# A change to a kernel

A Trainium2 kernel in Tile. Each change is traced through the code before it is run; then its result is given, and at the end why.

## The inputs

From the reference program:

~~~python
D_MODEL = 2048
BATCH = 1
SEQ = 256
DEPTH = 1
GRID_W = 64
CTX_LEN = 256
NORM_EPS = 1e-6
RW_HEADS = 16
RW_HEAD_DIM = 64
RW_WIDTH = RW_HEADS * RW_HEAD_DIM
RW_DECAY_RANK = 96
RW_ICLR_RANK = 96
RW_GATE_RANK = 64
RW_GN_EPS = 64e-5
RW_COLS = 3 * RW_WIDTH + 2 * RW_DECAY_RANK + 2 * RW_ICLR_RANK + RW_GATE_RANK
RW_SPLITS = (RW_WIDTH, 2 * RW_WIDTH, 3 * RW_WIDTH, 3 * RW_WIDTH + 2 * RW_DECAY_RANK,
             3 * RW_WIDTH + 2 * RW_DECAY_RANK + 2 * RW_ICLR_RANK)
GDN_HEADS = 8
GDN_HEAD_DIM = 128
GDN_WIDTH = GDN_HEADS * GDN_HEAD_DIM
GDN_CONV = 5
GDN_CHUNK = 64
GDN_CONV_COLS = 3 * GDN_WIDTH
GDN_AB_COLS = 4 * GDN_HEADS
GATE_COLS = 2 * D_MODEL
IN_SPLITS = (RW_COLS, RW_COLS + GDN_CONV_COLS, RW_COLS + GDN_CONV_COLS + GDN_WIDTH,
             RW_COLS + GDN_CONV_COLS + GDN_WIDTH + GDN_AB_COLS)
N_IN = IN_SPLITS[-1] + GATE_COLS
FFN_HIDDEN = -(-8 * D_MODEL // (3 * 256)) * 256
kernel_name = 'hybrid_rwkv7_gdn_dit_block'
~~~

The reference program's inputs, by name, type and shape:

~~~text
x: float32 [1, 256, 2048]
c: float32 [1, 2048]
ctx: float32 [1, 256, 2048]
c_ctx: float32 [2048]
w_ada: float32 [1, 2048, 12288]
b_ada: float32 [1, 12288]
norm1_w: float32 [1, 2048]
w_in: float32 [1, 2048, 11744]
rw_mu: float32 [1, 3520]
rw_w0: float32 [1, 2, 1024]
rw_w2: float32 [1, 2, 96, 1024]
rw_a0: float32 [1, 2, 1024]
rw_a2: float32 [1, 2, 96, 1024]
rw_g2: float32 [1, 64, 1024]
rw_k_k: float32 [1, 1024]
rw_k_a: float32 [1, 1024]
rw_r_k: float32 [1, 16, 64]
rw_ln_w: float32 [1, 1024]
rw_ln_b: float32 [1, 1024]
gdn_conv_w: float32 [1, 5, 3072]
gdn_a_log: float32 [1, 2, 8]
gdn_dt_bias: float32 [1, 2, 8]
gdn_norm_w: float32 [1, 128]
merge_p_a: float32 [1, 1024, 2048]
merge_p_b: float32 [1, 1024, 2048]
w_out: float32 [1, 2048, 2048]
norm2_w: float32 [1, 2048]
ffn_w_gate_up: float32 [1, 2048, 11264]
ffn_w_down: float32 [1, 5632, 2048]
final_norm_w: float32 [2048]
~~~

## The kernel

This version passes the check below. Parts that the changes do not touch are left out, as marked.

~~~python
import itertools
from contextlib import ExitStack
import numpy as np
import concourse.bacc as bacc
import concourse.bass as bass
import concourse.tile as tile
from concourse import mybir
from concourse.bass_utils import run_bass_kernel_spmd
F32 = mybir.dt.float32
F32R = mybir.dt.float32r
AF = mybir.ActivationFunctionType
ALU = mybir.AluOpType
PSUM = bass.MemoryType.PSUM
DRAM = bass.MemoryType.DRAM
P = 128
D = 2048
KT = D // P
T = 256
HID = 5632
NH = HID // P
NPAIR = 8
NGH = 8
DECAY = 0.6065306597126334
NHELD, NB = 10, 10
GATES_A, GATES_B = ((36,0,0,0,0,0,0,0),(0,0,0,0,0,4,0,0))
LAT = dict(dma=3.1, v=1.0, s=1.0, hop=dict(e=0.215, v=0.135, s=0.15, g=0.1), slack=0.1, own=0.09, grp=32, crank=-1, cg=4, into=0.14, back=0.2, cross=0.14, stay=0.0, gpace=1.6)
LNEXP = "natural_log_exp_and_others"
SIGM = "sigmoid_and_others"
UNIT = 64 * 64 + 64
FIRST = 11.0
_C = {}
# ... lines 32 to 37 left out
NC_COLS = _n
NR_COLS = 512
_P = {}
# ... lines 41 to 46 left out
NP_COLS = _n
def const_array():
    c = np.zeros((P, NC_COLS), np.float32)
    def put(name, a):
        lo, hi = _C[name]
        c[:, lo:hi] = np.asarray(a, np.float32).reshape(P, hi - lo)
# ... lines 53 to 60 left out
    same = (i % 16)[:, None] == np.arange(16)[None]
# ... lines 62 to 68 left out
    put("q2", (i[:, None] % 2) == np.arange(2)[None])
    put("eps", np.full((P, 1), 1e-6))
    put("gneps", np.full((P, 1), 64e-5))
    return c
class Places:
    def __init__(self, pool, arena, *tags):
        self.pool, self.slots, at = pool, {}, 0
        for tag, n, bufs in tags:
            self.slots[tag] = itertools.cycle([arena[:, at + n * i:at + n * i + n] for i in range(bufs)])
            at += n * bufs
    def tile(self, shape, dtype, tag=None, name=None, bufs=1):
        tag = tag or name
        if tag not in self.slots:
            return self.pool.tile(shape, dtype, tag=tag, name=name, bufs=bufs)
        t = next(self.slots[tag])[:, :int(np.prod(shape[1:]))]
        ax = "abcd"[:len(shape) - 1]
        return t.rearrange(f"p ({' '.join(ax)}) -> p {' '.join(ax)}", **dict(zip(ax, shape[1:])))
class Op:
    def __init__(self, lane, cost, call, mode=None, base=None):
        self.lane, self.cost, self.call, self.mode, self.base = lane, cost, call, mode, base
class Lane:
    def __init__(self, engine, fixed, each, own, hop):
        self.engine, self.fixed, self.each, self.own, self.hop, self.base = engine, fixed, each, own, hop + LAT["slack"], None
    def product(self, out, a):
        n, rows, m = int(np.prod(out.shape[1:])), a[0].shape[0], int(np.prod(a[0].shape[1:]))
        if a[0].dtype == F32R and n == T:
            return 0.1145, "full"
        if a[0].dtype == F32R:
            return 0.0065 + 0.000443 * n, "full"
        if rows >= 96 and m == P:
            return max(0.219, 0.012 + n * 4 / 2400), "full"
        mode = (rows, m)
        if rows < 64:
            return 0.0165, mode
        if rows == 64:
            return (0.064 if n > 64 else 0.048) if m < P else 0.02 + n * 4 / 2400, mode
        return (0.06 if m < 64 else 0.058), mode
# ... lines 106 to 120 left out
    def __getattr__(self, name):
        def op(out, *a, **k):
# ... lines 123 to 127 left out
            if name == "transpose" and len(a) == 2:
                cost, mode = 0.109, "full"
            elif name == "matmul":
                cost, mode = self.product(out, a)
# ... lines 132 to 136 left out
    def __init__(self, queue):
        self.queue, self.free = queue, 0.0
    def __call__(self, out, src, slow=1.0):
        self.queue.dma_start(out, src)
        cost = int(np.prod(out.shape)) * 4 / 360e3 * slow
        self.free = max(self.free, weave.now) + cost
        return self.free + LAT["dma"] - weave.now
class Banks:
    def __init__(self, pool, tag, n):
        self.pool, self.tag, self.free = pool, tag, [0.0] * n
    def tile(self):
        return self.pool.tile([P, 512], F32, tag=self.tag, name=self.tag)
class Ring(Banks):
    def __init__(self, tiles):
        self.tiles, self.free = list(tiles), [0.0] * len(tiles)
    def tile(self):
        return self.tiles.pop(0)
    def put(self, *tiles):
        self.tiles += tiles
        self.free += [weave.cur.shown()] * len(tiles)
class Piece:
    def __init__(self, rank, gen, now):
        self.rank, self.gen, self.end, self.lane, self.seen, self.want = rank, gen, now, None, now, None
    def at(self, lane):
        if self.lane is None:
            return max(self.end, self.seen)
        return max(self.end + (lane.own if lane is self.lane else self.lane.hop), self.seen)
    def shown(self):
        return max(self.end + (self.lane.hop if self.lane else 0.0), self.seen)
class Weave:
    def __init__(self):
        self.work, self.free, self.done, self.now, self.mode, self.cur, self.idle = [], {}, {}, 0.0, "full", None, True
    def add(self, rank, gen, at=None):
        now, cur = self.now, self.cur
        w = Piece(rank, gen, now if at is None else at)
        self.work.append(w)
        self.step(w, None)
        self.now, self.cur = now, cur
# ... lines 175 to 189 left out
    def there(self, w):
        x = w.want
        if isinstance(x, tuple) and isinstance(x[0], Banks):
            return len(x[0].free) >= len(x)
        return bool(x.free) if isinstance(x, Banks) else x in self.done
    def take(self, w):
        x = w.want
        w.want = None
        if isinstance(x, tuple) and isinstance(x[0], Banks):
            w.seen = max([w.seen] + [b.free.pop(0) for b in x])
            return [b.tile() for b in x]
        if isinstance(x, Banks):
            w.seen = max(w.seen, x.free.pop(0))
            return x.tile()
        w.seen = max(w.seen, self.done[x])
    def ready(self, *name):
        self.done[name] = self.cur.shown()
    def release(self, banks):
        banks.free.append(self.cur.shown())
    def turn(self, mode):
        return 0.0 if mode == self.mode else LAT["back"] if mode == "full" else LAT["into"] if self.mode == "full" else LAT["cross"]
    def run(self):
        while self.work:
# ... lines 213 to 216 left out
            for w in self.work:
# ... lines 218 to 221 left out
                elif isinstance(w.want, list):
                    lane = w.want[0].lane
                    start = max(self.free.get(lane, 0.0), w.at(lane))
                    if lane is self.tensor and self.mode != "full" and w.want[0].mode == "full":
                        start += LAT["stay"]
                    key = (start, w.rank)
# ... lines 228 to 243 left out
            if lane is self.tensor:
                ops, rest = ops[:LAT['grp']], ops[LAT['grp']:]
                if self.mode == "full" and ops[0].mode == "full" and start > self.free.get(lane, 0.0) + 0.02:
                    cost += 0.1
            w.want = rest or None
# ... lines 249 to 263 left out
def emit(ctx: ExitStack, tc, A, out, dbg=None):
    nc = tc.nc
    V, S, G, Q = nc.vector, nc.scalar, nc.gpsimd, nc.sync
    E = nc.tensor
    global weave
    weave = Weave()
# ... lines 270 to 274 left out
    cst = ent(tc.tile_pool(name="cst", bufs=1))
    wp = ent(tc.tile_pool(name="wp", bufs=2))
    rpad = ent(tc.tile_pool(name="rpad", bufs=1, side="right")).tile([P, 8], F32, name="rpad")
    pmm = ent(tc.tile_pool(name="pmm", bufs=3, space=PSUM))
    pa = ent(tc.tile_pool(name="pa", bufs=2, space=PSUM))
    pi = ent(tc.tile_pool(name="pi", bufs=1, space=PSUM))
    psq = ent(tc.tile_pool(name="psq", bufs=2, space=PSUM))
    dpool = ent(tc.tile_pool(name="dpool", bufs=1, space=DRAM))
    C = cst.tile([P, NC_COLS - NR_COLS], F32, name="C")
    Q.dma_start(C, A["consts"][:, :NC_COLS - NR_COLS])
    CR = cst.tile([P, NR_COLS], F32R, name="CR")
    PR = cst.tile([P, NP_COLS], F32, name="PR")
    Q.dma_start(PR, A["prm"])
    def c_(name):
        return C[:, _C[name][0]:_C[name][1]]
    def p_(name, i=None, rows=P):
        lo, hi = _P[name]
        if i is None:
            return PR[:rows, lo:hi]
        return PR[:rows, lo + i:lo + i + 1]
    ident, bd64 = c_("ident"), c_("bd64")
    onesr = CR[:, :P]
# ... lines 297 to 303 left out
    eps, gneps = c_("eps"), c_("gneps")
    mmb, pab, pib, psb = Banks(pmm, "mm", 3), Banks(pa, "pa", 2), Banks(pi, "pi", 1), Banks(psq, "s", 2)
    def pst(pool, tag, shape=None):
        return pool.tile([P, 512], F32, tag=tag, name=tag)
    mod = cst.tile([P, 96], F32, name="mod")
    NMU = 29
    om = cst.tile([P, NMU], F32, name="om")
    mq = cst.tile([P, NMU, 4], F32, name="mq")
    mc = cst.tile([P, NMU, 2], F32, name="mc")
# ... lines 313 to 318 left out
    omka = cst.tile([P, 8], F32, name="omka")
    V.tensor_scalar(omka, p_("ka"), -1.0, 1.0, ALU.mult, ALU.add)
    scanm = cst.tile([P, 512], mybir.dt.bfloat16, name="scanm")
    V.memset(scanm, 1.0)
    V.memset(scanm.rearrange("p (c t) -> p c t", t=64)[:, :, 0:1], 0.0)
    lpad = cst.tile([P, 24], F32, name="lpad")
# ... lines 325 to 328 left out
    def load_w(src, M, nk, kchunk=8, ks=0, into=None):
# ... lines 330 to 332 left out
        for k0, k1 in zip([ks] + ends, ends):
            n = k1 - k0
            if into is None:
                raw = wpool[0].tile([P, 8, P], F32, tag="wraw", name="wraw", bufs=wbufs[0])
                hi = wpool[0].tile([P, 8, P], F32R, tag="whi", name="whi", bufs=wbufs[1])
                lo = wpool[0].tile([P, 8, P], F32R, tag="wlo", name="wlo", bufs=wbufs[2])
            else:
                raw = into[2].tile([P, 8, P], F32, tag="wr", name="wr")
# ... lines 341 to 351 left out
    def gemm(ps, wt, X, n, first=True, last=True):
        Xh, Xl = X
        for i, (k, hi, lo) in enumerate(wt):
            E.matmul(ps, hi, Xh[:, k, :n], start=first and i == 0, stop=False)
            E.matmul(ps, hi, Xl[:, k, :n], start=False, stop=False)
            E.matmul(ps, lo, Xh[:, k, :n], start=False, stop=last and i == len(wt) - 1)
    def split(hi, lo, src):
        S.copy(hi, src)
        V.tensor_sub(lo, src, hi.bitcast(F32))
    hx_ctx = ExitStack()
    hx = hx_ctx.enter_context(tc.tile_pool(name="hx", bufs=1, side="right", reuse_waits="tile"))
    HX, HC = (tuple(hx.tile([P, KT, T], F32R, tag=a + b, name="h" + a + b) for b in "hl") for a in "xc")
    H2 = tuple(zip(HX, HC))
    def rms_scale(pool, parts, n, name):
        ps = pst(pa, "pa")
        for i, sq in enumerate(parts):
            E.matmul(ps[:, :n], ones, sq, start=i == 0, stop=i == len(parts) - 1)
        r = pool.tile([P, n], F32, tag=name, name=name)
        S.activation(r, ps[:, :n], AF.Ln, bias=eps, scale=1.0 / D)
        S.activation(r, r, AF.Exp, scale=-0.5)
        return r
    def square_sum(pool, src, acc, first):
        sq = pool.tile([P, T], F32, tag="sq", name="sq", bufs=3)
        S.activation(acc if first else sq, src, AF.Square)
        return sq
    ck = cst.tile([P, KT, 2], F32, name="ck")
    Q.dma_start(ck, A["ck"])
    S.activation(ck, ck, AF.Silu)
    crow = dpool.tile([D], F32, name="crow")
    scr = [dpool.tile([2 * 8 * 2 * UNIT], F32, name=f"scr{i}") for i in range(2)]
    tscr = [dpool.tile([2 * 8 * 2 * UNIT], F32, name=f"tscr{i}") for i in range(2)]
    NE = 8
    with tc.tile_pool(name="p0", bufs=1) as p0, \
            tc.manual_schedule(engines={mybir.EngineType.PE, mybir.EngineType.DVE, mybir.EngineType.Activation,
                                        mybir.EngineType.SP}):
        zero = p0.tile([P, 130], F32, name="zero")
        G.memset(zero, 0.0)
        cr = p0.tile([P, NR_COLS], F32, name="cr")
        Q.dma_start(cr, A["consts"][:, NC_COLS - NR_COLS:])
        S.copy(CR, cr)
        modc = p0.tile([P, 32], F32, name="modc")
        c16 = p0.tile([16, P], F32, name="c16")
        Q.dma_start(c16, A["cvec"].rearrange("(k p) -> k p", p=P))
        S.activation(c16, c16, AF.Silu)
        xt = p0.tile([P, KT, T], F32, name="xt")
        ct = p0.tile([P, KT, T], F32, name="ct")
        ckr = p0.tile([P, KT, 2, 16], F32, name="ckr")
        low = [pst(pi, "pi"), pst(pmm, "mm"), pst(psq, "s"), pst(psq, "s"), pst(pmm, "mm"), pst(pa, "pa")]
        LOWS = ((0, P, 512), (P, P, 512), (2 * P, P, 512), (3 * P, 96, 512), (480, P, 512), (608, P, T))
        NL = 736
        aws, lws = {}, {}
        def load_ada(e, c):
            w = aws[e, c] = p0.tile([P, 4, 4, P], F32, tag="aw", name="aw", bufs=6)
            Q.dma_start(w, A["ada_first"][e, :, 4 * c:4 * c + 4])
        def load_low(e):
            lws[e] = [wp.tile([P, 8, P], F32, tag="wraw", name="wraw", bufs=3).rearrange("p k m -> p (k m)")[:, :NL]
                      for _ in range(2)]
            for k in range(2):
                Q.dma_start(lws[e][k], A["w_low"][e, :, k])
# ... lines 411 to 418 left out
        ps = pst(pa, "pa")
        for k in range(KT):
            sq = p0.tile([P, 2, T], F32, tag="sq", name="sq", bufs=2)
# ... lines 422 to 424 left out
        rs = p0.tile([P, 2, T], F32, name="rs")
# ... lines 426 to 428 left out
        s1 = p0.tile([P, 2, 16], F32, name="s1")
        def ada_part(ps, e, c):
            for i in range(4):
                k = 4 * c + i
                for g in range(4):
                    E.matmul(ps[32 * g:32 * g + 32, 0:P], ckr[:, k].rearrange("p a b -> p (a b)"), aws[e, c][:, i, g],
                             start=k == 0, stop=k == KT - 1)
        def rows_of(e, ps, between):
            rows = p0.tile([P, 2, T], F32, tag="sq", name="rows", bufs=2)[:, 0, 0:P]
            V.tensor_copy(rows, ps[:, 0:P])
            pt = pst(pa, "pa")
            E.transpose(pt[:, 0:P], rows, ident)
            for _ in between:
                pass
# ... lines 443 to 455 left out
        def low_split(e):
            res = []
            for k in range(2):
                pool = p0 if e % 2 else wp
                pair = []
                for t in ("whi", "wlo"):
                    if t == "wlo" and e == k == 0:
                        V.memset(wp.tile([P, 32], F32, tag="wpad", name="wpad", bufs=1), 0.0)
                    pair.append(pool.tile([P, 8, P] if pool is wp else [P, NL], F32R, tag=f"{t}{k}" if pool is p0 else t, name=t,
# ... lines 465 to 472 left out
        def low_products(e, w):
            for ps, (o, m, n) in zip(low, LOWS):
                for k in range(2):
                    hi, lo = (t[:, o:o + m] for t in w[k])
                    todo = [(a, w_, X) for w_, part in ((hi, 0), (hi, 1), (lo, 0)) for a, X in enumerate(H2[part][:n // T])]
                    for i, (a, w_, X) in enumerate(todo):
                        E.matmul(ps[:m, T * a:T * a + T], w_, X[:, 2 * e + k, :], start=e == k == i == 0,
                                 stop=e == NE - 1 and k == 1 and i == len(todo) - 1)
                yield
        before = None
# ... lines 483 to 502 left out
        for t in tscr:
            Q.dma_start(t.rearrange("(p a n) -> p a n", p=P, a=8), zero.unsqueeze(1).to_broadcast([P, 8, 130]))
    def shift(ps, M, j, dst, ctx_part=True):
        n = 512 if ctx_part else T
        yield s.activation(dst[:M, :n], ps[:M, :n], AF.Identity, scale=om[:M, j:j + 1])
        pg = ps[:M, 0:T].rearrange("p (r w) -> p r w", w=64)
        dg = dst[:M, 0:T].rearrange("p (r w) -> p r w", w=64)
        def add(o, i, sc):
            return v.scalar_tensor_tensor(o, i, sc, o, ALU.mult, ALU.add)
        yield add(dg[:, :, 1:64], pg[:, :, 0:63], mq[:M, j, 0:1])
        yield add(dg[:, :, 0:63], pg[:, :, 1:64], mq[:M, j, 1:2])
        yield add(dst[:M, 64:T], ps[:M, 0:T - 64], mq[:M, j, 2:3])
        yield add(dst[:M, 0:T - 64], ps[:M, 64:T], mq[:M, j, 3:4])
        if ctx_part:
            yield add(dst[:M, T + 1:512], ps[:M, T:511], mc[:M, j, 0:1])
            yield add(dst[:M, T:511], ps[:M, T + 1:512], mc[:M, j, 1:2])
    def blocks(t, n):
        a = t[0:16]
        return bass.AP(a.tensor, a.offset, [[1040, n], [64, 16], [1, 16]])
    def unit_rows(t, h, u0, nu):
        a = t[0:16]
        return bass.AP(a.tensor, a.offset + (2 * u0 + h) * UNIT, [[64, 64], [2 * UNIT, nu], [1, 64]])
    def invert(pool, Lt, parts, nu, which, full, fill, half_way=None, early=None):
        h2 = nu // 2
        sl, tl = scr[which], tscr[which]
        T0 = pool.tile([P, nu, 64], F32, tag="iv0", name="T0")
        us = (slice(0, h2), slice(h2, nu))
        flip = T0[:, us[0]]
        for h in range(2):
            r = slice(64 * h, 64 * h + 64)
            for u0, ap in parts(h, 0):
                yield v.transpose(flip[r, u0:u0 + ap.shape[1], :], ap)
            w = dq(unit_rows(sl, h, 0, h2), flip[r], 2)
            for u0, ap in parts(h, 1):
                w = dq(unit_rows(sl, h, h2 + u0, ap.shape[1]), ap, 2)
        yield w
        nb = nu * 8
        xt = pool.tile([P, 512], F32, tag="XT", name="XT")
        X, TT = (xt[:, i:i + 256].rearrange("p (a b) -> p a b", a=16) for i in (0, 256))
# ... lines 542 to 545 left out
        prod = pool.tile([P, 64], F32, tag="prod", name="prod")
# ... lines 547 to 558 left out
        Tx = pool.tile([P, nu, 64], F32, tag="ivx", name="Tx", bufs=2)
        for h in range(2):
            r = slice(64 * h, 64 * h + 64)
            dq(T0[r, us[0]], unit_rows(tl, h, 0, h2), 2)
            w = dq(Tx[r, us[1]], unit_rows(tl, h, h2, h2), 2)
        yield w
        yield v.transpose(Tx[:, us[0]], T0[:, us[0]])
        yield v.transpose(T0[:, us[1]], Tx[:, us[1]])
        def N_(h, u):
            return T0[64 * h:64 * h + 64, u, :]
        def Nt_(h, u):
            return Tx[64 * h:64 * h + 64, u, :]
        fours = [(h, u, 32 * b, slice(64 * h + 32 * b, 64 * h + 32 * b + 32)) for u in range(nu) for h in range(2) for b in range(2)]
        qm = pool.tile([P, 256], F32, tag="qm", name="Qm") if half_way else xt
        Qm = qm[:, :16 * nu].rearrange("p (u c) -> p u c", c=16)
        ps = yield pib
        pv = ps[:, 0:32 * nu].rearrange("p (k u c) -> p k u c", k=2, c=16)
        yield [e.matmul(pv[r, 0, u], Lt(h, u)[b:b + 32, b:b + 32], T0[r, u, b + 16 * (u // h2):b + 16 * (u // h2) + 16],
                        start=True, stop=True) for h, u, b, r in fours]
        for d in range(2):
            yield v.scalar_tensor_tensor(Qm[:, us[d]], pv[:, 0, us[d]], low16[:, d:d + 1],
                                         eye16[:, d].unsqueeze(1).to_broadcast([P, h2, 16]), ALU.mult, ALU.add)
        yield [e.matmul(pv[r, 1, u], Tx[r, u, b:b + 32], Qm[r, u, :], start=True, stop=True) for h, u, b, r in fours]
        for h in range(2):
            yield [(s.copy if h else v.tensor_copy)(T0[r, us[d], b + 16 * d:b + 16 * d + 16], pv[r, 1, us[d]])
                   for d in range(2) for b in (0, 32) for r in (slice(64 * h + b, 64 * h + b + 32),)]
        weave.release(pib)
        yield v.transpose(Tx, T0)
        quads = []
        for i in range(h2):
            for h in range(2):
                for d in range(2):
                    src, dst = 2 * h + d, 2 * h + 1 - d
                    quads.append((i, h, h2 * d + i, slice(32 * src, 32 * src + 32), slice(32 * dst, 32 * dst + 32),
                                  slice(32 * d, 32 * d + 32), slice(32 - 32 * d, 64 - 32 * d)))
        def out(t, d, h, ps, low):
            rows = slice(64 * h + 32 * d, 64 * h + 32 * d + 32) if low else slice(64 * h + 32 - 32 * d, 64 * h + 64 - 32 * d)
            cols = slice(32 - 32 * d, 64 - 32 * d) if low else slice(32 * d, 32 * d + 32)
            return (s.copy if h else v.tensor_copy)(t[rows, us[d], cols],
                                                    ps[rows, 0:32 * h2].rearrange("p (i c) -> p i c", c=32))
        ps = yield pib
        yield [e.matmul(ps[dst, 32 * i:32 * i + 32], Lt(h, u)[cs, cd], T0[src, u, cs], start=True, stop=True)
               for i, h, u, src, dst, cs, cd in quads]
        qo = qm[:, 128:256].rearrange("p (i c) -> p i c", c=32) if half_way else pool.tile([P, h2, 32], F32, tag="ivo", name="qo")
        yield v.tensor_copy(qo, ps[:, 0:32 * h2].rearrange("p (i c) -> p i c", c=32))
        yield [e.matmul(ps[src, 32 * i:32 * i + 32], qo[dst, i, :], Tx[dst, u, cd], start=True, stop=True)
               for i, h, u, src, dst, cs, cd in quads]
        for h in range(2):
            yield [out(Tx, d, h, ps, True) for d in range(2)]
        weave.release(pib)
        if full:
            ps = yield pib
            yield [e.matmul(ps[dst, 32 * i:32 * i + 32], Tx[dst, u, cd], qo[dst, i, :], start=True, stop=True)
                   for i, h, u, src, dst, cs, cd in quads]
            for h in range(2):
                yield [out(T0, d, h, ps, False) for d in range(2)]
            weave.release(pib)
        return N_, Nt_, Tx
    oad = dpool.tile([8, P, T], F32, name="oad")
    abd = dpool.tile([4, 32, P], F32, name="abd")
    gtok = cst.tile([P, 4, 16], F32, name="gtok")
    btok = cst.tile([P, 4, 16], F32, name="btok")
    negc = cst.tile([P, 4, 16], F32, name="negc")
    eta = cst.tile([P, 4, 16], F32, name="eta")
    egl = cst.tile([P, 4, 16], F32, name="egl")
    sgd_ = dpool.tile([8, P, 4, 512], F32, name="sgd_")
    arp = ent(tc.tile_pool(name="arp", bufs=1))
    apad = arp.tile([P, 72], F32, name="apad")
    V.memset(apad, 0.0)
    arena = arp.tile([P, 8520], F32, name="arena")
# ... lines 629 to 632 left out
    rs = rk_ctx.enter_context(tc.tile_pool(name="rs", bufs=1, reuse_waits="tile"))
    def c3(t):
        return t.rearrange("p (c t) -> p c t", t=64)
# ... lines 636 to 638 left out
    def pick(t, i, j):
        end = j + 1 if j > i else j - 1
        return t[:, i:None if end < 0 else end:j - i]
    ets = rs.tile([P, 3, 16], F32, tag="et", name="et")
    pr = [{} for _ in range(NPAIR)]
    def turn(src, g0, ng, put):
        ps = yield pab
        yield [e.transpose(ps[:, P * g:P * g + P], src[:, P * (g0 + g):P * (g0 + g) + P], ident) for g in range(ng)]
        for j in range(2):
            yield [put(j, i, ps[half[i], 0:P * ng].rearrange("p (g k) -> p g k", k=P)[:, :, 64 * j:64 * j + 64])
                   for i in range(2)]
        weave.release(pab)
    CG = LAT['cg']
    NQ = KT // CG
    def quarters(tag, n, dtype):
        return [t[:, k:k + CG] for t in [wp.tile([P, 8, P], dtype, tag=tag, name=tag, bufs=n) for _ in range(n)] for k in range(0, 8, CG)]
    raws, his, los = quarters("wraw", 3, F32), Ring(quarters("whi", 2, F32R)), Ring(quarters("wlo", 2, F32R))
    turns = [itertools.cycle(t) for t in (raws, his.tiles[:], los.tiles[:])]
    raws, spare = Ring(raws[:3]), raws[3:]
    for b in (pib, mmb, psb, psb, mmb, pab):
        b.free.pop()
    pr[0]["kps"], pr[0]["rps"] = low[4], low[5]
    sgd = rs.tile([P, T], F32, tag="sgd", name="sgd")[:64]
    def lowrank_out(p, j, ps, so):
        yield s.activation(so, ps, AF.Sigmoid, bias=p_("w0" if j < 2 else "a0", 8 * (j % 2) + p))
        weave.release(psb)
        yield s.dma_start(sgd_[p, :, j], so)
        yield 2.5
        if j == 3:
            weave.ready("lowrank", p)
    landed = {}
    def lora(p):
        landed["lora", p] = weave.now + dq(spare[p % 2][:96], A["lora"][p // 2, :, 4 * (p % 2):4 * (p % 2) + 4])
    def lowrank():
        yield FIRST
        yield s.preload_act_table_set(SIGM)
        lin = [rs.tile([P, 2, 4, 2, 64], F32, tag="KBm", name="lin", bufs=3).rearrange("p a b c d -> p (a b c d)")[:96] for _ in range(2)]
        lin = [t[:, n:n + 512] for t in lin for n in (0, 512)]
        raw = rs.tile([P, 4, 64], F32, tag="Y", name="raw").rearrange("p a b -> p (a b)")[:64]
        ab = rs.tile([P, 512], F32, tag="XT", name="ab")[:32]
        for j, b in ((0, pib), (2, psb), (1, mmb), (3, psb)):
            ps = low[j]
            yield from shift(ps, 96, 24 + j, lin[j])
            if j < 2:
# ... lines 683 to 688 left out
        out = rs.tile([P, 2, 8, 2, 64], F32, tag="VX", name="lo").rearrange("p i a b c -> p (i a b c)")
        out = [out[:, n:n + 512] for n in range(0, 2048, 512)]
        for p in range(NPAIR):
            if p == 2:
                yield from shift(raw, 64, 28, sgd, ctx_part=False)
                yield s.activation(sgd, sgd, AF.Sigmoid)
                yield "prepared", 0, 1
# ... lines 696 to 708 left out
    def prepare(p):
# ... lines 710 to 714 left out
        k = rs.tile([P, 512], F32, tag="k", name="k")
# ... lines 716 to 719 left out
        r = rs.tile([P, T], F32, tag="r", name="r")
        yield from shift(o["rps"], P, p, r, ctx_part=False)
        weave.release(mmb if p else pab)
        weave.ready("rdone", p)
# ... lines 724 to 726 left out
        kk = rs.tile([P, 512], F32, tag="kkn", name="kkn")
        yield s.activation(kk, k, AF.Square, scale=p_("kk", p))
        ps = yield pab
        yield e.matmul(ps, bd64, kk, start=True, stop=True)
        inv = rs.tile([P, 512], F32, tag="t1", name="inv")
        yield s.activation(inv, ps, AF.Ln, bias=eps)
        weave.release(pab)
        yield s.activation(inv, inv, AF.Exp, scale=-0.5)
        yield v.scalar_tensor_tensor(kk, k, p_("kk", p), inv, ALU.mult, ALU.mult)
        for d in range(2):
            if p:
                yield "grams", p - 1, d
            sg = rs.tile([P, 512], F32, tag="sg", name="sg")
            dq(sg, sgd_[p, :, d, :])
            ic = rs.tile([P, 512], F32, tag="ic", name="ic", bufs=2)
            yield dq(ic, sgd_[p, :, 2 + d, :])
            cs = sg
            ei = rs.tile([P, 8, 65], F32, tag="ei", name="ei")
            if d == 0:
                G.memset(ei[:, :, 0:1], 1.0)
                inc, exc, end = ei[:, :, 1:65], ei[:, :, 0:64], ei[:, :, 64:65]
                yield v.tensor_tensor_scan(cs, scanm, sg, 0.0, ALU.mult, ALU.add)
            else:
                G.memset(ei[:, :, 64:65], 1.0)
                inc, exc, end = ei[:, :, 0:64], ei[:, :, 1:65], ei[:, :, 0:1]
                yield v.tensor_tensor_scan(cs[:, ::-1], scanm, sg[:, ::-1], 0.0, ALU.mult, ALU.add)
            yield s.activation(inc, c3(cs), AF.Exp, scale=-DECAY)
            en = rs.tile([P, 512], F32, tag="t1", name="en")
            yield s.activation(en, cs, AF.Exp, scale=DECAY)
            if not d:
                if p > 1:
# ... lines 758 to 761 left out
                o["LT"] = rs.tile([P, 2, 8, 64], F32, tag="LT", name="LT", bufs=2)
            yield v.tensor_copy(et[:, 8 * d:8 * d + 8].unsqueeze(2), end)
            la = o["la", d] = rs.tile([P, 4, 2, P], F32, tag=f"LAl{d}", name="LAl", bufs=3)
            lc = o["lc", d] = rs.tile([P, 4, 2, 64], F32, tag=f"LAc{d}", name="LAc", bufs=2)
# ... lines 766 to 769 left out
            kd = rs.tile([P, 512], F32, tag=f"kd{d}", name="kd")
            yield v.tensor_scalar(kd, ic, p_("ka", p), omka[:, p:p + 1], ALU.mult, ALU.add)
            yield v.tensor_mul(kd, kd, k)
            if d == 0:
                if p > 2:
                    yield "out", p - 3
                o["kb"] = kb = rs.tile([P, T], F32, tag="bon", name="bon", bufs=3)
# ... lines 777 to 788 left out
    def grams(p, d):
        o = pr[p]
        yield "prepared", p, d
        LT, la, lc, ic, kt = o["LT"], o["la", d], o["lc", d], o["ic", d], o["kt", d]
        def m4(a, b, rows):
            return rmask[rows, d, a:b].unsqueeze(1).to_broadcast([64 if rows != slice(0, P) else P, 4, b - a])
        p1, p2 = yield pab, pab
        yield [e.matmul(ps[h if src is ic else half[1 - j], 64 * c:64 * c + 64], src[h, T + 64 * c:T + 64 * c + 64],
# ... lines 797 to 815 left out
        if d == 0:
            o["Pm"] = rs.tile([P, 2, 4, 64], F32, tag="Pm", name="Pm", bufs=3)
        yield v.tensor_mul(o["Pm"][:, d], pv[:, :, 64:P], m4(64, P, slice(0, P)))
        weave.release(pab)
        if d == 0:
# ... lines 821 to 824 left out
            o["KB"] = [rs.tile([P, 2, 4, 2, 64], F32, tag=t, name="KB", bufs=n) for t, n in (("KBm", 3), ("KBc", 2))]
        else:
            yield "grams", p, 0
        KB = o["KB"]
        for src, off in ((ic, 0), (kt, 1)):
# ... lines 830 to 832 left out
    def inverse(p):
        o = pr[p]
        for d in range(2):
            yield "LT", p, d
        if p:
            yield "inverse", p - 1
        LT = o["LT"]
        _, o["Tt"], _ = yield from invert(rs, lambda h, u: LT[64 * h:64 * h + 64, u // 8, u % 8, :],
                                          lambda h, d: [(0, LT[64 * h:64 * h + 64, d])], 16, p % 2, False, g, early=("scan", p - 2) if p > 1 else None)
        weave.ready("inverse", p)
    def values(p):
        o = pr[p]
        yield "vgemm", p
        o["v"] = val = spare[2].rearrange("p k m -> p (k m)") if p % 2 else rs.tile([P, 512], F32, tag="v", name="v")
# ... lines 847 to 850 left out
        ps = yield pab
# ... lines 852 to 855 left out
    VX, VXS = [], []
    def scan(r):
        oa_, ob_, last, more = pr[r - 1], pr[min(r, NPAIR - 1)], r > 0, r < NPAIR
        def turned(i, g0):
            return turn(ob_["v"], g0, 2, lambda j, q, w: s.copy(
                VX[i].rearrange("p (d c) s k -> p d c s k", d=2)[half[1 - j], :, q::2, j, :],
                w.unsqueeze(1).to_broadcast([64, 2, 2, 64])))
# ... lines 863 to 865 left out
        if not VX:
            VXS.append(rs.tile([P, 2, 8, 2, 64], F32, tag="VX", name="VX"))
# ... lines 868 to 875 left out
        if last:
            Y = rs.tile([P, 4, 64], F32, tag="Y", name="Y")
# ... lines 878 to 880 left out
        for m in range(4):
# ... lines 882 to 893 left out
            R1 = rs.tile([P, T], F32, tag="y2", name="R1")
# ... lines 895 to 899 left out
            fresh = [True, True]
            def add(o, j, x, y, stop=False):
                start, fresh[j] = fresh[j], False
                return e.matmul(o, x, y, start=start, stop=stop)
            ops = []
# ... lines 905 to 915 left out
            def states(t):
                return t.rearrange("p (q c t) -> p q c t", c=2, t=64)
# ... lines 918 to 957 left out
        g2 = rs.tile([P, P], F32, tag="gate", name="g2")[:64]
        Q.dma_start(g2, A["g2"][:, P * p:P * p + P])
        ps = yield pab
        yield e.matmul(ps[:, T:], g2, sgd, start=True, stop=True)
        gate = rs.tile([P, T], F32, tag="y3", name="gate")
# ... lines 963 to 965 left out
        y2 = rs.tile([P, T], F32, tag="y2", name="y2")
# ... lines 967 to 970 left out
        yield s.activation(y2, y2, AF.Exp, scale=-0.5)
# ... lines 972 to 979 left out
    gts_ = dpool.tile([40, P, T], F32, name="gts_")
    gate_next = iter(range(40))
    def gate_out(pool, j, ps):
        g = pool.tile([P, T], F32, tag="gt", name="gt")
        yield s.copy(g, ps[:, :T])
        weave.release(mmb)
        Q.dma_start(gts_[j], g)
        if j == 39:
            weave.ready("gates")
    def fetch(parts, i):
        for q, part in enumerate(parts):
            raw = yield raws
            landed[i, q] = raw, weave.now + dq(raw[:, :part.shape[1]], part)
            weave.ready("asked", i, q)
            yield 0.0
# ... lines 995 to 1007 left out
    def weights(parts, i):
        weave.add(LAT['crank'], fetch(parts, i))
        weave.add(LAT['crank'], cast(parts, i))
    def quarters_of(src):
        return [src[:, k:k + CG, :] for k in range(0, src.shape[1], CG)]
    casts = {}
    OA, OB, PA, gts = [], [], [], []
    def both(dst, src, i, n):
        yield s.copy(dst[0][:, i:i + n], src)
        yield v.tensor_sub(dst[1][:, i:i + n], src, dst[0][:, i:i + n].bitcast(F32))
    def merge_in():
        yield "out", NPAIR - 1
        for what in "KV":
            yield what + "gemm", NGH - 1
        oa = hx.tile([P, 2, 8, T], F32R, tag="ch", name="oa")
        OA.extend((oa[:, 0], oa[:, 1]))
        PA.append(hx.tile([P, KT, T], F32, tag="cl", name="PA"))
        yield dq(PA[0][:, 0:8], oad.rearrange("k p t -> p k t"))
        for i in range(0, 8, 2):
            yield from both(OA, PA[0][:, i:i + 2], i, 2)
        weave.ready("merge")
    def first_merge(j, ps, last):
        yield s.copy(PA[0][:, j], ps[:, :T])
        weave.release(mmb)
        weave.ready("evicted", j)
        if last:
            weave.ready("merged")
    def merge_gates():
        yield ("sides",)
        yield ("gates",)
        for i, tag in enumerate(("xh", "xl")):
            gts.append(hx.tile([P, KT, T], F32, tag=tag, name="gts"))
# ... lines 1040 to 1054 left out
    def second_merge(j, n, ps, bank=mmb):
        yield "gated", j // 2 * 2
        m = gts[1][:, j:j + n]
        yield v.tensor_mul(m, ps[:, :T * n].rearrange("p (j t) -> p j t", j=n), m)
        weave.release(bank)
        yield v.tensor_add(PA[0][:, j:j + n], PA[0][:, j:j + n], m)
    def merge_heads():
        yield ("merged",)
        t = hx.tile([P, 2, 8, T], F32R, tag="ch", name="ob2")
        OB.extend((t[:, 0], t[:, 1]))
        for h in range(NGH):
            yield "gout", h
            yield from both(OB, ob[:, h:h + 1], h, 1)
            weave.ready("part", h)
    def products():
# ... lines 1070 to 1086 left out
        NPARTS = dict(p=2, b=2, f=2, l=1)
        held, homes = [], (mmb, mmb, mmb, pib, pab)
        def choose():
            for i, (what, p, need) in enumerate(todo):
                if need is None or weave.done.get(need, 1e9) <= weave.now:
                    return todo.pop(i)
        def source(what, p):
            if what in "pf":
                return quarters_of(A["pa" if what == "p" else "pb"][p])
            if what == "b":
                return [A["pb"][p, :, 0:CG], A["pb"][p, :, CG:NGH - 1]]
            if what == "l":
                return [A["pb"][p:min(p + CG, NHELD), :, NGH - 1].rearrange("j p m -> p j m")]
            return quarters_of(A["w128"][48 + p if what == "g" else 3 * p + "kvr".index(what) if what in "kvr" else 24 + 3 * p + "KVQ".index(what)])
        i, asked, ahead = 0, 0, []
        def ask(more, sure=False):
            nonlocal asked
            while todo and sum(NPARTS.get(x[0], NQ) for x in ahead) < more:
# ... lines 1105 to 1114 left out
        while todo or ahead:
# ... lines 1116 to 1123 left out
            if what == "l":
# ... lines 1125 to 1127 left out
                for j in range(p, min(p + CG, NHELD)):
                    for n, (w, part) in enumerate(((hi, 0), (hi, 1), (lo, 0))):
                        yield e.matmul(held[j // 2][:, T * (j % 2):T * (j % 2) + T], w[:, j - p], OB[part][:, NGH - 1, :],
                                       start=False, stop=j % 2 == 1 and n == 2)
                    if j % 2:
                        weave.add(150, second_merge(j - 1, 2, held[j // 2], homes[j // 2]))
# ... lines 1134 to 1188 left out
    shared = dict(kta=("LAl0", 1024, 3), LTg=("LAl1", 1024, 3), Rg=("ivx", T, 2), iv0=("LAc0", 512, 2),
                  vt=("LAc1", 512, 2), KBc=("KBc", 1024, 2), KBm=("KBm", 1024, 3), qm=("sgd", T, 1), Qe=("Pm", 512, 3), Vn=("bon", T, 3),
                  TF=("VX", 2048, 1), St0=("Y", T, 1), St1=("y3", T, 1), arow=("y2", T, 1))
# ... lines 1192 to 1194 left out
    class Shared:
        def __init__(self):
            self.arena, self.iv = Places(None, arena, *gplaces), []
        def tile(self, shape, dtype, tag=None, name=None, bufs=1):
            tag = tag or name
            if tag in ("iv0", "ivx"):
                if len(self.iv) < 3:
                    self.iv.append(self.again([P, 512], "iv0") if self.iv else extra()[:, 0:512])
                else:
                    self.iv.append(self.iv.pop(0))
                return self.iv[-1].rearrange("p (a b) -> p a b", b=shape[2])
            return self.again(shape, tag, name)
        def again(self, shape, tag, name="iv"):
            if tag not in shared:
                return self.arena.tile(shape, F32, tag=tag, name=name)
            own, n, bufs = shared[tag]
            t = rpool.tile(first[own], F32, tag=own, name=name, bufs=bufs)
            if len(first[own]) > 2:
                ax = "abcd"[:len(first[own]) - 1]
                t = t.rearrange(f"p {' '.join(ax)} -> p ({' '.join(ax)})")
            ax = "abcd"[:len(shape) - 1]
            t = t[:, :int(np.prod(shape[1:]))]
            return t.rearrange(f"p ({' '.join(ax)}) -> p {' '.join(ax)}", **dict(zip(ax, shape[1:])))
    gs = Shared()
    ex = []
    def extra():
        if not ex:
            ex.append(gs.tile([P, 1024], F32, tag="KBm", name="extra"))
        return ex[0]
    hd = [{} for _ in range(NGH)]
    nbtok = cst.tile([P, 4, 16], F32, name="nbtok")
    ghi = cst.tile([P, 4, 16], F32R, name="ghi")
    glo = cst.tile([P, 4, 16], F32, name="glo")
    al = cst.tile([P, 1], F32, name="al")
    ob = gs.tile([P, 8, T], F32, name="ob")
    gorder = ([2, 3, 0, 1], [3, 2, 1, 0])
    TF, vts, PTs = [], [], []
    def begin():
# ... lines 1233 to 1235 left out
        l2s = gs.tile([P, 512], F32, tag="l2s", name="sc")
        sp, bet, t0, t1 = (l2s[:, i:i + P] for i in range(0, 512, P))
        t2 = gs.tile([P, 512], F32, tag="Ed0", name="t2")[:, 0:P]
        yield dq(sp, abd.rearrange("b r t -> (b r) t"))
        yield s.activation(bet, sp, AF.Sigmoid)
        yield s.activation(sp, sp, AF.Identity, bias=p_("dtb"))
        yield s.preload_act_table_set(LNEXP)
        yield s.activation(t0, sp, AF.Abs)
        yield s.activation(t0, t0, AF.Exp, scale=-1.0)
# ... lines 1245 to 1256 left out
        ps = yield pab
# ... lines 1258 to 1278 left out
        tfs = gs.tile([P, 2, 8, P], F32, tag="TF", name="TF")
# ... lines 1280 to 1282 left out
        weave.ready("places")
    def conv(ps, j, dst, n):
        w = lambda t: p_("conv", 5 * j + t)
        yield s.activation(dst[:, 0:T * n], ps[:, 0:T * n], AF.Identity, scale=w(2))
        pv = ps[:, 0:T * n].rearrange("p (s t) -> p s t", s=n)
        dv = dst[:, 0:T * n].rearrange("p (s t) -> p s t", s=n)
        for t in (0, 1, 3, 4):
            o = t - 2
# ... lines 1291 to 1296 left out
    def l2n(t, n, scale=1.0):
        sq = gs.tile([P, 512], F32, tag="l2s", name="l2s")
        yield s.activation(sq[:, :n], t[:, :n], AF.Square)
        ps = yield pab
        yield e.matmul(ps[:, :n], ones, sq[:, :n], start=True, stop=True)
        yield s.activation(sq[:, :n], ps[:, :n], AF.Ln, bias=eps)
        weave.release(pab)
        yield s.activation(sq[:, :n], sq[:, :n], AF.Exp, scale=-0.5)
        yield v.scalar_tensor_tensor(t[:, :n], t[:, :n], scale, sq[:, :n], ALU.mult, ALU.mult)
    def features(h):
# ... lines 1307 to 1313 left out
        o["k"] = k = gs.tile([P, 512], F32, tag="kf", name="kf")
        vq = gs.tile([P, 768], F32, tag="vq", name="vq")
# ... lines 1316 to 1327 left out
    def tokens(h):
# ... lines 1329 to 1334 left out
        o["kta"] = kta = gs.tile([P, 2, 4, P], F32, tag="kta", name="kta")
        if h < 2:
            vts.append(gs.tile([P, 4, P], F32, tag="vt", name="gvt"))
        o["vt"] = vt = vts[h % 2]
        ps = yield pab
# ... lines 1340 to 1342 left out
        ps = yield pab
# ... lines 1344 to 1349 left out
    def decays(h):
# ... lines 1351 to 1358 left out
        for d in range(2):
            col = 8 * d + h
            gm = [rpool.tile([P, 512], F32R, tag=t, name="gm") for t in ("k", "kkn")]
# ... lines 1362 to 1364 left out
            ps = yield pab
            yield [e.matmul(ps, aftr[:, d], t, start=i == 0, stop=False) for i, t in enumerate(gm)] + [
                e.matmul(ps.rearrange("p (b c) -> p b c", b=4), far, aftr[:, d].unsqueeze(1).to_broadcast([P, 4, P]),
                         start=False, stop=True)]
            ed = gs.tile([P, 4, P], F32, tag=f"Ed{d}", name="Ed")
# ... lines 1370 to 1372 left out
            if d == 0:
# ... lines 1374 to 1377 left out
                o["Qe"] = gs.tile([P, 2, T], F32, tag="Qe", name="Qe")
# ... lines 1379 to 1385 left out
    def head_grams(h):
# ... lines 1387 to 1396 left out
        o["LT"] = LT = gs.tile([P, 8, P], F32, tag="LTg", name="LT")
# ... lines 1398 to 1412 left out
    def head_inverse(h):
# ... lines 1414 to 1420 left out
        LT = o["LT"]
# ... lines 1422 to 1431 left out
        ps = yield pib
        yield [f for b in range(4) for f in
               (e.matmul(ps[64:128, 64 * b:64 * b + 64], LT[0:64, b, 64:128], N64(0, b), start=True, stop=True),
                e.matmul(ps[0:64, 64 * b:64 * b + 64], LT[64:128, 4 + b, 0:64], N64(1, 4 + b), start=True, stop=True))]
        q3 = gs.tile([P, 4, 64], F32, tag="qm", name="q3")
        yield v.tensor_copy(q3.rearrange("p b c -> p (b c)"), ps[:, 0:T])
        yield [f for b in range(4) for f in
               (e.matmul(ps[0:64, T + 64 * b:T + 64 * b + 64], q3[64:128, b, :], T64(1, b), start=True, stop=True),
                e.matmul(ps[64:128, T + 64 * b:T + 64 * b + 64], q3[0:64, b, :], T64(0, 4 + b), start=True, stop=True))]
# ... lines 1441 to 1444 left out
    def head_scan(h):
# ... lines 1446 to 1455 left out
        O = gs.tile([P, 2, P], F32, tag="O", name="O")
        St = None
        for n in range(4):
            bs = (gorder[0][n], gorder[1][n])
            R = [vt[:, bs[d], :] for d in range(2)]
            if n:
# ... lines 1462 to 1464 left out
                Rg = gs.tile([P, 2, P], F32, tag="Rg", name="Rg")
# ... lines 1466 to 1469 left out
                R = [Rg[:, d, :] for d in range(2)]
            ps = yield psb
            yield [e.matmul(ps[:, P * d:P * d + P], tf[:, 4 * d + bs[d], :], R[d], start=True, stop=True) for d in range(2)]
            Vn = gs.tile([P, 2, P], F32, tag="Vn", name="Vn")
# ... lines 1474 to 1476 left out
            if n < 3:
                ps = yield psb
                yield [e.matmul(ps[:, P * d:P * d + P], kta[:, d, bs[d], :], Vn[:, d, :], start=True, stop=True) for d in range(2)]
                Sn = gs.tile([P, 2, P], F32, tag=f"St{n % 2}", name="St")
# ... lines 1481 to 1497 left out
        y2 = gs.tile([P, T], F32, tag="gy2", name="gy2")
        yield s.activation(y2, Of, AF.Square)
        ps = yield psb
# ... lines 1501 to 1503 left out
        yield s.activation(y2, y2, AF.Exp, scale=-0.5)
# ... lines 1505 to 1509 left out
    NLATE = 8
    gq = apad[:, 0:48]
    def ada_half(w, cB, acc):
        return v.scalar_tensor_tensor(w, w, 1.0, cB, ALU.mult, ALU.mult, accum_out=acc)
# ... lines 1514 to 1527 left out
    def ada_rest():
        yield ("places",)
        yield "out", NPAIR - 1
        cB, kx = [gs.tile([P, 1024], F32, tag="KBc", name="aw") for _ in range(2)]
        ws = [gs.tile([P, 1024], F32, tag="KBm", name="aw") for _ in range(2)]
# ... lines 1533 to 1535 left out
        gr = gs.tile([P, T], F32, tag="arow", name="gr")[:, 0:48 - NLATE]
        yield dq(cB, crow[1024:2048].partition_broadcast(P))
        def row_tile(i):
            w = ws[i % len(ws)]
            yield dq(w, A["ada_rest"][i, :, 1024:2048])
            yield ada_half(w, cB, gr[:, i:i + 1])
            weave.ready("added", i)
# ... lines 1543 to 1570 left out
        weave.tensor = e
        weave.free[e] = FIRST
# ... lines 1573 to 1575 left out
    PA = PA[0]
    x1p = Places(None, arena, ("x1", KT * T, 1), ("rs", T, 1), ("ssum", T, 1), ("graw", 64, 1), ("s2", 16, 1), ("pad", 176, 1),
                 ("cb", 2048, 1), ("sq", T, 3), ("m", T, 2))
    x1 = x1p.tile([P, KT, T], F32, name="x1")
    ssum = x1p.tile([P, T], F32, name="ssum")
    Q.dma_start(x1, A["xT"])
    m_ctx = ExitStack()
    mp = m_ctx.enter_context(tc.tile_pool(name="mp", bufs=1, reuse_waits="tile"))
    M = (mp.tile([P, KT, T], F32R, name="mh"), mp.tile([P, KT, T], F32R, name="ml"))
    def split_merged(j, n):
        split(M[0][:, j:j + n], M[1][:, j:j + n], PA[:, j:j + n])
# ... lines 1587 to 1590 left out
    def cast_to(n):
        while len(there) < min(n, len(parts)):
            raw, hi, lo = (next(t) for t in turns)
            Q.dma_start(raw, parts[len(there)])
            S.copy(hi, raw)
            V.tensor_sub(lo, raw, hi.bitcast(F32))
            there.append((hi, lo))
    def block(ps, first, ks, X):
        nk = len(ks)
        cast_to(first + nk // CG)
        wt = [(k, *(t[:, i % CG] for t in there[first + i // CG])) for i, k in enumerate(ks)]
        gemm(ps, wt, X, T)
        cast_to(first + nk // CG + 3)
    with tc.manual_schedule(engines={mybir.EngineType.PE, mybir.EngineType.DVE, mybir.EngineType.Activation,
                                     mybir.EngineType.SP}):
        for j in range(NB, KT):
            ps = pst(pmm, "mm")
            block(ps[:, 0:T], (j - NB) * NGH // CG, range(NGH), OB)
            m = x1p.tile([P, T], F32, tag="m", name="m")
# ... lines 1610 to 1617 left out
        zap = ent(tc.tile_pool(name="zap", bufs=1, reuse_waits="tile", side="right"))
        W4 = zap.tile([P, 2, 4, KT, P], F32R, tag="za", name="w4")
        S.preload_act_table_set(LNEXP)
        at = (KT - NB) * NGH // CG
        cB = mp.tile([P, 1024], F32, name="cB")
        gr = mp.tile([P, NLATE], F32, name="gr")
        Q.dma_start(cB, crow[1024:2048].partition_broadcast(P))
        adds = dict(zip((1, 2, 4, 6, 8, 10, 12, 13), range(NLATE)))
        for j in range(KT):
# ... lines 1627 to 1634 left out
            raw = zap.tile([P, CG, P], F32, tag="wr", name="wr", bufs=2)
# ... lines 1636 to 1639 left out
            if j in adds:
                i = adds[j]
                w = mp.tile([P, 1024], F32, tag="aw", name="aw", bufs=2)
# ... lines 1643 to 1651 left out
    with tc.tile_pool(name="fp", bufs=1, reuse_waits="tile") as fp:
        Hf = (fp.tile([P, KT, T], F32R, name="hfh"), fp.tile([P, KT, T], F32R, name="hfl"))
        s2 = x1p.tile([P, 16], F32, name="s2")
        V.scalar_tensor_tensor(s2, mod[:, 64:80], 1.0, p_("n2"), ALU.add, ALU.mult)
        for k in range(KT):
            hb = x1p.tile([P, T], F32, tag="m", name="hb")
# ... lines 1658 to 1666 left out
        Z = (zap.tile([P, 2, 32, T], F32R, tag="za", name="za"), fp.tile([P, 2, NH - 32, T], F32R, name="zb"))
        cb = x1p.tile([P, 4, 512], F32, name="cb")
        Q.dma_start(cb, A["cvec"].partition_broadcast(P).rearrange("p (a d) -> p a d", a=4))
        graw = x1p.tile([P, 16, 4], F32, name="graw")
        for j in range(NH):
# ... lines 1672 to 1677 left out
            g = fp.tile([P, T], F32, tag="g", name="g", bufs=2)
# ... lines 1679 to 1683 left out
            if 2 <= j < 34:
                for a in range(2):
                    c = (j - 2) // 2
                    i = 2 * (j % 2) + a
                    w = fp.tile([P, 512], F32, tag="aw", name="aw", bufs=3)
# ... lines 1689 to 1710 left out
def layouts(x, c, ctx, c_ctx, w_ada, b_ada, norm1_w, w_in, rw_mu, rw_w0, rw_w2, rw_a0, rw_a2,
# ... lines 1712 to 1715 left out
    def tok(a):
        return np.ascontiguousarray(np.asarray(a, f).T.reshape(KT, P, T).transpose(1, 0, 2))
    def cols(w, idx, m=P):
        w = np.asarray(w, f)
        K = w.shape[0]
        out = np.empty((len(idx), P, K // P, m), f)
        for i, s in enumerate(idx):
            out[i] = w[:, s:s + m].reshape(K // P, P, m).transpose(1, 0, 2)
        return out
    def pp(a):
        return np.asarray(a, f).reshape(-1, P).T
    A = {}
    A["consts"] = const_array()
    prm = np.zeros((P, NP_COLS), f)
    def put(name, a):
        lo, hi = _P[name]
        a = np.asarray(a, f)
        prm[:a.shape[0], lo:hi] = a
# ... lines 1734 to 1750 left out
    for name, a in (("alog", gdn_a_log), ("dtb", gdn_dt_bias)):
        put(name, np.tile(np.pad(np.asarray(a[0], f).reshape(16, 1), ((0, 16), (0, 0))), (4, 1)))
# ... lines 1753 to 1786 left out
def kernel(**inputs):
    arrays = layouts(**{k: np.asarray(v) for k, v in inputs.items()})
    nc = bacc.Bacc("TRN2", target_bir_lowering=False, num_devices=1, dynamic_dma_scratch_size=1024)
    A = {k: nc.dram_tensor(k, a.shape, F32, kind="ExternalInput").ap() for k, a in arrays.items()}
    out = nc.dram_tensor("out", (P, KT, T), F32, kind="ExternalOutput").ap()
    with tile.TileContext(nc, schedule_with_timeline_sim=True) as tc, ExitStack() as ctx:
        emit(ctx, tc, A, out)
    r = run_bass_kernel_spmd(nc, [arrays], core_ids=[0])
    o = r.results[0]["out"]
    return np.ascontiguousarray(o.transpose(1, 0, 2).reshape(D, T).T).reshape(1, T, D)
~~~

## The check

Each version is built for the chip and then run in the instruction-level simulator with its race detector on. The run must end, and the outputs must be finite and agree with the reference within bounds. A version can fail by a data race, a semaphore race, a deadlock, NaN or inf, wrong values, a read of memory that it has not written, or a refusal by the build. The simulator fills memory that was never written with NaN and refuses most reads of bytes that still belong to an earlier tile. Tile gives a tile its slot at its first write; tiles of one tag take their slots in the order in which the code first writes them, while other ready work may be reordered; a deadlock over slots is found when the kernel is built. The race detector takes semaphore waits and drains, with what follows from them, as order. Queue order serves between TensorE's matmuls and transposes, except in the row-tile case below; on another engine it does not order a compute instruction's write after an earlier compute instruction's read, whatever the distance. It also counts as data races, when nothing orders them, two engines on one PSUM bank and 32-partition quadrant, reads included; two matmuls from different row tiles of one tiling mode into one bank and quadrant; and two Pool instructions in which different Q7 cores both read or both write the same 16 partitions, the cores being counted from each operand's start partition. A wait on an engine's compute instruction covers its earlier compute instructions. Most reads of SBUF or PSUM bytes last written under another tensor's name are refused, padding included.

## Change 1, to the kernel above

~~~diff
--- before.py
+++ after.py
@@ -591,28 +591,25 @@
                     src, dst = 2 * h + d, 2 * h + 1 - d
                     quads.append((i, h, h2 * d + i, slice(32 * src, 32 * src + 32), slice(32 * dst, 32 * dst + 32),
                                   slice(32 * d, 32 * d + 32), slice(32 - 32 * d, 64 - 32 * d)))
-        def out(t, d, h, ps, low):
+        def out(t, d, h, low):
             rows = slice(64 * h + 32 * d, 64 * h + 32 * d + 32) if low else slice(64 * h + 32 - 32 * d, 64 * h + 64 - 32 * d)
             cols = slice(32 - 32 * d, 64 - 32 * d) if low else slice(32 * d, 32 * d + 32)
+            o = 0 if low else 32 * h2
             return (s.copy if h else v.tensor_copy)(t[rows, us[d], cols],
-                                                    ps[rows, 0:32 * h2].rearrange("p (i c) -> p i c", c=32))
+                                                    ps[rows, o:o + 32 * h2].rearrange("p (i c) -> p i c", c=32))
         ps = yield pib
         yield [e.matmul(ps[dst, 32 * i:32 * i + 32], Lt(h, u)[cs, cd], T0[src, u, cs], start=True, stop=True)
                for i, h, u, src, dst, cs, cd in quads]
         qo = qm[:, 128:256].rearrange("p (i c) -> p i c", c=32) if half_way else pool.tile([P, h2, 32], F32, tag="ivo", name="qo")
         yield v.tensor_copy(qo, ps[:, 0:32 * h2].rearrange("p (i c) -> p i c", c=32))
+        o = 32 * h2
         yield [e.matmul(ps[src, 32 * i:32 * i + 32], qo[dst, i, :], Tx[dst, u, cd], start=True, stop=True)
-               for i, h, u, src, dst, cs, cd in quads]
+               for i, h, u, src, dst, cs, cd in quads] + [
+            e.matmul(ps[dst, o + 32 * i:o + 32 * i + 32], Tx[dst, u, cd], qo[dst, i, :], start=True, stop=True)
+            for i, h, u, src, dst, cs, cd in quads if full]
         for h in range(2):
-            yield [out(Tx, d, h, ps, True) for d in range(2)]
+            yield [out(Tx, d, h, True) for d in range(2)] + [out(T0, d, h, False) for d in range(2) if full]
         weave.release(pib)
-        if full:
-            ps = yield pib
-            yield [e.matmul(ps[dst, 32 * i:32 * i + 32], Tx[dst, u, cd], qo[dst, i, :], start=True, stop=True)
-                   for i, h, u, src, dst, cs, cd in quads]
-            for h in range(2):
-                yield [out(T0, d, h, ps, False) for d in range(2)]
-            weave.release(pib)
         return N_, Nt_, Tx
     oad = dpool.tile([8, P, T], F32, name="oad")
     abd = dpool.tile([4, 32, P], F32, name="abd")
~~~

### Trace

1. The diff is one hunk, inside `invert`, with five edits.
 - `out` loses its `ps` argument and reads `ps` by closure. It gains the column offset `o = 0 if low else 32 * h2`.
 - A new `o = 32 * h2` stands in `invert`.
 - The second list over `quads` gains, when `full`, the matmuls into `ps[dst, o + 32 * i:...]`, in the same `pib` tile (pool `pi`, one bank).
 - The copy lists gain `out(T0, d, h, False)` when `full`.
 - The `if full:` block goes, with its `yield pib`, its fresh tile and its `weave.release(pib)`.

2. Which callers are affected? `inverse` passes `nu` = 16 and `full` = `False`. Both `if full` lists are then empty, and `o` in `out` is 0. The closure reads the `ps` of the latest `ps = yield pib`, the same tile as the old argument. That path emits the instructions it emitted before. The call in `head_inverse` is left out. The printed lines after it use `N64(0, b)` and `N64(1, 4 + b)` as matmul operands, which are whole 64×64 blocks of `T0` through `N_`. Only `out(T0, d, h, False)` fills the off-diagonal 32×32 parts of `T0`. Unit indices reach 4 + 3 = 7, and `LT` is `[P, 8, P]`. This points to `full` true with `nu` = 8 and `h2` = 4, and the trace uses those numbers.

3. Do the columns fit the bank? `o` = 128. The old list writes columns 0 to 128 and the new list 128 to 256, of 512. With `h2` = 8 the range would be 256 to 512, still inside. The two lists write disjoint bytes of one bank.

4. Are the values the same? The new matmuls read `Tx[dst, u, cd]` and `qo[dst, i, :]`. Before the change they ran after the copies `out(Tx, d, h, True)`. Those copies write rows `64h + 32d` onward and columns `32 - 32d` onward, for units `us[d]`. For d = 0, h = 0 that is rows 0 to 32 and columns 32 to 64. The matmul for d = 0, h = 0 reads `dst` rows 32 to 64, `cd` columns 32 to 64. For d = 1 the copy writes rows 32 to 64, columns 0 to 32, and the matmul reads rows 0 to 32, columns 0 to 32. The reads are diagonal blocks, written by `v.transpose(Tx, T0)`, so moving them ahead of the copies changes no operand.

5. Do the written-bits disturb anything? Every matmul has `start=True, stop=True`. The Trainium skill, PSUM — Partial Sum Buffer, states that a first matmul clears bits over its bank and quadrants and leaves the data in place. Nothing accumulates here, so the new matmuls leave columns 0 to 128 intact.

6. Are the copies' reads written? `out(T0, 0, 0, False)` reads rows 32 to 64, columns 128 to 256. The quads (i, 0, d = 0) have `dst` = quadrant 1 and write columns 128 + 32i for i = 0 to 3. For h = 1, d = 1 the rows are 64 to 96, and `dst` = 2·1 + 1 − 1 = 2 matches. All four quadrants are covered. For h = 0, VectorE reads quadrants 0 and 1. For h = 1, ScalarE reads quadrants 2 and 3. The two readers never share a quadrant. Each copy is a read of the tile on another engine than the writer, and Tile puts waits between such pairs.

7. Which row tile and quadrant does each matmul use? Both operands start at partition `32 * dst`, so the row tile is `dst` in both lists. All are 32×32 products, one tiling mode.
 - Old list: row tile `dst`, output quadrant `src`.
 - New list: row tile `dst`, output quadrant `dst`.

 By hand, for each i:
 - h = 0, d = 0: src 0, dst 1.
 - h = 0, d = 1: src 1, dst 0.
 - h = 1, d = 0: src 2, dst 3.
 - h = 1, d = 1: src 3, dst 2.

 In the old list, quadrant 0 is written only from row tile 1, quadrant 1 from row tile 0, quadrant 2 from row tile 3 and quadrant 3 from row tile 2. This holds for i = 0, the middle trips and i = 3. In the new list, quadrant q is written from row tile q.

8. What separated different row tiles in the passing code? The first list over `quads` uses row tile `src` into quadrant `dst`. That gives quadrant 1 from row tile 0 and quadrant 0 from row tile 1, the same pairing as the second list. In addition, `v.tensor_copy(qo, ...)` stands between those two lists. The third list, with quadrant q from row tile q, had its own tile from `ps = yield pib`. With `bufs=1` that tile got the bank only after the earlier tile's release. The release depended on the copies into `Tx`, which waited on the second list. That semaphore chain went out with the `if full:` block.

9. What orders the two lists now? They are neighbours on TensorE in one yielded list of 16 + 16 matmuls. `LAT['grp']` is 32, so they form a single group.
 - The last old matmul into quadrant 0 is i = 3, h = 0, d = 0, from row tile 1, into columns 96 to 128.
 - The first new matmul into quadrant 0 is i = 0, h = 0, d = 1, from row tile 0, into columns 128 to 160.
 - The new matmul's inputs, `Tx` and `qo`, were already waited for by the old list. No later VectorE or ScalarE instruction stands between them.
 - The outputs are disjoint bytes, and Tile gives two TensorE instructions in one PSUM tile queue order only.

 The Trainium skill, PSUM — Partial Sum Buffer, says different row tiles cannot access one bank at once and that software must synchronise them. It also records that two such writes into one bank and quadrant raise the collision error. The check counts this pair as a data race and does not accept queue order for it. The same holds in quadrants 1, 2 and 3.

10. Could a left-out line add a wait? `__getattr__` and `run` are partly left out and are not guessed at. The printed `turn` and `mode` lines only add time to the cost model. Both lists also have the same mode, `(32, 32)`.

11. Are the bank tokens balanced? One `yield pib` and one `weave.release(pib)` were removed together, so the count in `pib.free` stays even and no piece waits for a missing token. No SBUF tile is added, and the operands remain in SBUF with outputs in PSUM.

12. Weighing: values, written bytes, bank size and tokens all close. The open fault is step 9, where row tiles 1 and 0 write quadrant 0 of the `pi` bank with no semaphore between them. It does not depend on the schedule and arises at the first head's inversion. It rests on `full` being true there, which step 2 infers from the use of `N64`. The forecast is a data race reported by the detector.

Verdict before the run: it fails with a data race (chance of passing: 10 in 100).

### Result

The version failed with a data race.

~~~text
PsumBankConflict: PSUM bank conflict (core 0): PE WRITE(pi_12976) and the earlier PE WRITE(pi_12976) both use PSUM bank 5, partitions 32-63, and nothing orders them: the earlier instruction is PE instruction #8756 and engine PE is only synchronized with PE instructions through #8735. PSUM collision: two Tensor Engine matmuls from different row tiles (stationary operands at SBUF partitions 0 and 32, tiling mode 32x32) write the same PSUM bank quadrant (partitions 32-63 and 32-63) without ordering. The PE array runs different row tiles of one tiling mode concurrently; on trn2 this is NRT error 1004 (PSUM_COLLISION) at 4 or more fp32 columns per matmul and silently wrong sums at 1-2 columns.
Prior Instruction I-13025 :  PE Matmult out=[dt.float32@pi_12976_set+16480:[[512, 32], [1, 32]]] in=[dt.float32@iv_12769_set+448:[[512, 32], [1, 32]], dt.float32@Qm_12833_set+224:[[256, 32], [1, 32]]] start_tensor_calc=True stop_tensor_calc=True tile_size=(32, 32) tile_position=(0, 32) 
Current Instruction I-13028 :  PE Matmult out=[dt.float32@pi_12976_set+16512:[[512, 32], [1, 32]]] in=[dt.float32@Qm_12833_set+8320:[[256, 32], [1, 32]], dt.float32@iv_12769_set+16416:[[512, 32], [1, 32]]] start_tensor_calc=True stop_tensor_calc=True tile_size=(32, 32) tile_position=(32, 32) 
~~~

## Trying a fix

Step 9 found this fault. In quadrant 1, I-13025 is the old list's i = 3 (h = 0, d = 1) and I-13028 the added list's i = 0 (h = 0, d = 0), from row tiles 0 and 32. The repair must give each quadrant one row tile.

~~~diff
--- before.py
+++ after.py
@@ -596,6 +596,7 @@
             cols = slice(32 - 32 * d, 64 - 32 * d) if low else slice(32 * d, 32 * d + 32)
             o = 0 if low else 32 * h2
+            src = slice(64 * h + 32 * d, 64 * h + 32 * d + 32)
             return (s.copy if h else v.tensor_copy)(t[rows, us[d], cols],
-                                                    ps[rows, o:o + 32 * h2].rearrange("p (i c) -> p i c", c=32))
+                                                    ps[src, o:o + 32 * h2].rearrange("p (i c) -> p i c", c=32))
         ps = yield pib
         yield [e.matmul(ps[dst, 32 * i:32 * i + 32], Lt(h, u)[cs, cd], T0[src, u, cs], start=True, stop=True)
@@ -606,5 +607,5 @@
         yield [e.matmul(ps[src, 32 * i:32 * i + 32], qo[dst, i, :], Tx[dst, u, cd], start=True, stop=True)
                for i, h, u, src, dst, cs, cd in quads] + [
-            e.matmul(ps[dst, o + 32 * i:o + 32 * i + 32], Tx[dst, u, cd], qo[dst, i, :], start=True, stop=True)
+            e.matmul(ps[src, o + 32 * i:o + 32 * i + 32], Tx[dst, u, cd], qo[dst, i, :], start=True, stop=True)
             for i, h, u, src, dst, cs, cd in quads if full]
         for h in range(2):
~~~

Both lists now write quadrant `src` from row tile `dst`, so queue order serves. Columns 128 to 256 stay separate and the bank tokens are unchanged. The copies into `T0` now read quadrant `src` and write rows `dst`, a move across partitions such as `turn` makes by 64 rows. VectorE still reads only quadrants 0 and 1, ScalarE 2 and 3. The remaining risk is a fault elsewhere that the stop hid; it looks small. Chance of passing: 88 in 100.

The patched version passed the check.

The run confirms the pairing of row tiles and quadrants in the simulator; the patched version was not run on a chip. The patch cures the fault: each quadrant of the tile now takes both lists from one row tile, so queue order serves, and no wait was added. The merged list and the single `pib` tile stay. The copies into `T0` now move 32 partitions. The printed `q3` matmuls already keep such a pairing. The fix did not have to give each quadrant one row tile: a semaphore wait between the two lists, or a bank for each list, would also have served. The comparison with `turn` rests on `half`, whose definition is left out.

## Why change 1 failed

The Trainium skill, PSUM — Partial Sum Buffer, gives the vendor's rule: different row tiles must not access one bank at the same time, and software must synchronise them. The measured error, and what the check counts, concern two row tiles in one bank and quadrant; the patched lists still write the bank from four row tiles, each into its own quadrant. In the kernel before the change, `ps = yield pib` under `if full:` protected the third list: its tile followed the copies into `Tx`. On a chip the harm would be real: with 32 fp32 columns per matmul, an overlap raises error 1004.

The trace in hindsight. Steps 7 to 9 decided it, with the right cause. Step 9 worked quadrant 0; the message reports quadrant 1, which step 9 covered with "The same holds in quadrants 1, 2 and 3".

Step 2 is false in "Only `out(T0, d, h, False)` fills the off-diagonal 32×32 parts of `T0`": `dq(T0[r, us[0]], ...)` and `v.transpose(T0[:, us[1]], Tx[:, us[1]])` write all 64 columns earlier.

Step 2 inferred `full`, `nu` = 8 and `h2` = 4 for a left-out call. The message confirms them: the added list starts at column 128 = 32·4, and offset 448 = 7·64 is unit 7. Steps 9 and 10 rested on the partly left-out `run` and `__getattr__`; the message shows that no wait ordered the pair. Step 12's "first head" is not named by the message.

The patched version shows that the shared bank was not itself the fault: the two lists still share it.

To carry over. When a change merges small tiled matmuls into one PSUM tile or removes the tile change between them, list the row tile and output quadrant of each matmul. Two row tiles of one tiling mode writing one bank and quadrant need a semaphore wait or an explicit drain between them, separate banks, or operands or outputs moved so that each quadrant has one row tile, even at disjoint columns.
